# A change to a kernel

A Trainium2 kernel in raw Bass. Each change is traced through the code before it is run; then its result is given, and at the end why.

## The inputs

From the reference program:

~~~python
D_MODEL = 1024
BATCH = 1
SEQ = 1024
DEPTH = 1
DEC_BATCH = 1
DEC_SEQ = 512
PAST_LEN = 128
MIX_WIDTH = D_MODEL
POOL_WIDTH = MIX_WIDTH // 2
HG_WIDTH = MIX_WIDTH - POOL_WIDTH
POOL_WINDOWS = (2, 4, 8, 16)
POOL_GROUPS = len(POOL_WINDOWS)
POOL_GROUP_DIM = POOL_WIDTH // POOL_GROUPS
HG_EXPAND = 128
HG_HEADS = HG_WIDTH // HG_EXPAND
HG_DK = HG_EXPAND
HG_DV = HG_WIDTH // HG_HEADS
CHUNK = 16
IN_COLS = POOL_WIDTH + 5 * HG_WIDTH
N_GROUPS = 4
EXPERTS_PER_GROUP = 8
N_EXPERTS = N_GROUPS * EXPERTS_PER_GROUP
TOP_K = 2
D_EXPERT = D_MODEL // 2
EXPERT_BLOCK = 128
EPS = 1e-6
kernel_name = 'hybrid_pool_hgrn2_hiermoe_encoder'
_drawn_inputs = setup_inputs
def setup_inputs(seed: int = 0) -> dict:
    key = jax.random.key(seed)
    ks = jax.random.split(key, 20)
    def nrm(k, shape, scale):
        return jax.random.normal(k, shape, jnp.float32) * scale
    return {
        'x_prompt': nrm(ks[0], (BATCH, SEQ, D_MODEL), 1.0),
        'x_sample': nrm(ks[1], (DEC_BATCH, DEC_SEQ, D_MODEL), 1.0),
        'w_in': nrm(ks[2], (DEPTH, D_MODEL, IN_COLS), D_MODEL ** -0.5),
        'w_out': nrm(ks[3], (DEPTH, MIX_WIDTH, D_MODEL), MIX_WIDTH ** -0.5),
        'pool_w': nrm(ks[4], (DEPTH, POOL_GROUPS, POOL_GROUP_DIM, POOL_GROUP_DIM), POOL_GROUP_DIM ** -0.5),
        'pool_scale': 1.0 + nrm(ks[5], (DEPTH, POOL_WIDTH), 0.02),
        'hg_lb_fwd': nrm(ks[6], (DEPTH + 1, HG_WIDTH), 0.5),
        'hg_lb_bwd': nrm(ks[7], (DEPTH + 1, HG_WIDTH), 0.5),
        'hg_norm_gain': 1.0 + nrm(ks[8], (DEPTH, HG_DV), 0.02),
        'norm_mix': 1.0 + nrm(ks[9], (DEPTH, D_MODEL), 0.02),
        'norm_ffn': 1.0 + nrm(ks[10], (DEPTH, D_MODEL), 0.02),
        'router_group_w': nrm(ks[11], (DEPTH, D_MODEL, N_GROUPS), D_MODEL ** -0.5),
        'router_group_b': nrm(ks[12], (DEPTH, N_GROUPS), 0.01),
        'router_expert_w': nrm(ks[13], (DEPTH, D_MODEL, N_EXPERTS), D_MODEL ** -0.5),
        'router_expert_b': nrm(ks[14], (DEPTH, N_EXPERTS), 0.01),
        'expert_w1': nrm(ks[15], (DEPTH, N_EXPERTS, D_MODEL, D_EXPERT), D_MODEL ** -0.5),
        'expert_w3': nrm(ks[16], (DEPTH, N_EXPERTS, D_MODEL, D_EXPERT), D_MODEL ** -0.5),
        'expert_w2': nrm(ks[17], (DEPTH, N_EXPERTS, D_EXPERT, D_MODEL), D_EXPERT ** -0.5),
        'norm_final': 1.0 + nrm(ks[18], (D_MODEL,), 0.02),
    }
def setup_inputs(seed=0):
    import zlib
    import numpy as np
    out = dict(_drawn_inputs(seed))
    spreads = {}
    factors = {'pool_scale': 8.324,
     'hg_norm_gain': 11.744,
     'router_group_b': 15.991,
     'router_expert_b': 16.537,
     'norm_final': 8.404,
     'norm_ffn': 3.816}
    for name, (base, spread) in spreads.items():
        noise = np.random.default_rng([zlib.crc32(name.encode()), seed]).standard_normal(out[name].shape)
        drawn = base * np.exp(spread * noise) if base else spread * noise
        out[name] = jnp.asarray(drawn.astype(out[name].dtype))
    for name, factor in factors.items():
        out[name] = (out[name] * factor).astype(out[name].dtype)
    return out
~~~

## The kernel

This version passes the check below. Parts that the changes do not touch are left out, as marked.

~~~python
import concourse.bass as bass
from concourse import mybir
from contextlib import ExitStack
P = 128
D = 1024
KT = D // P
T_PROMPT, T_SAMPLE = 1024, 512
T = T_PROMPT + T_SAMPLE
NT = T // P
GT = 512
NG = T // GT
BG = GT // P
HEADS = 4
SUB = 32
NSUB = P // SUB
WIDTH = 512
Q, FF, FB, OG, VAL = range(5)
SECTION_COLUMN = [1 * WIDTH, 2 * WIDTH, 3 * WIDTH, 5 * WIDTH, 4 * WIDTH]
SECTIONS = len(SECTION_COLUMN)
UNITS = SECTIONS * NG
POOLS = 4
POOL_UNITS = POOLS * NG
WINDOWS = (2, 4, 8, 16)
PAD = 8
POOL_W = T + 4 * PAD
EPS = 1e-6
FWD, BWD = 0, 1
STEPS = [(BWD, 2), (BWD, 1), (BWD, 0), (FWD, 0), (FWD, 1), (FWD, 2)]
NEW_SEQUENCE = {(BWD, 2), (BWD, 1), (FWD, 0), (FWD, 2)}
NS = len(STEPS)
BEFORE, PER_STEP = 3, 2
assert BEFORE + NS * PER_STEP == UNITS
W_LOADS = [(), (0,), (), (1,), (2,), (3, 4)]
N_GROUPS, PER_GROUP = 4, 8
NE = N_GROUPS * PER_GROUP
NLOG = N_GROUPS + NE
FE = 512
FT = FE // P
MAX_BLOCKS = (2 * T + NE * (P - 1)) // P
MIN_BLOCKS = 2 * T // P
SLOTS = MAX_BLOCKS * P
C_MIX, C_SCALE, C_GAIN, C_LB = 0, KT, KT + POOLS, KT + POOLS + 1
C_N = C_LB + 4 * HEADS
R_FFN, R_FINAL, R_BIAS = 0, D, 2 * D
R_N = 2 * D + NLOG
def pool_column(t):
    return PAD + t + (2 * PAD if t >= T_PROMPT else 0)
def static(i, value):
    return isinstance(i, int) and i == value
def trunk_program(nc, x_all, w_in, w_out, pool_w, cols, rows, inv_count, router_w,
                  w1, w3, w2, out):
    f32, i32, u32 = mybir.dt.float32, mybir.dt.int32, mybir.dt.uint32
    ALU, ACT, AX = mybir.AluOpType, mybir.ActivationFunctionType, mybir.AxisListType
    ds = bass.ds
    def scratch(name, shape, dt=f32):
        return nc.dram_tensor(name, shape, dt, kind="Internal").ap()
    u_dram = scratch("u_dram", (HEADS * SECTIONS * P, T))
    mix_dram = scratch("mix_dram", (KT * P, T))
    x1_dram = scratch("x1_dram", (T, D))
    xn_dram = scratch("xn_dram", (T, D))
    y_dram = scratch("y_dram", (SLOTS, D))
    always, mixing = ExitStack(), ExitStack()
    def sb(stack, name, shape, dt=f32):
        return stack.enter_context(nc.sbuf_tensor(name, shape, dt))
    with always:
        def sem(name):
            return always.enter_context(nc.semaphore(name))
        bank = [always.enter_context(nc.psum_tensor(f"bank{i}", [P, 512], f32)) for i in range(8)]
# ... lines 69 to 71 left out
        eps_col = sb(always, "eps_col", [P, 1])
        ss = sb(always, "ss", [P, 2])
        rstd = sb(always, "rstd", [P, 2])
# ... lines 75 to 86 left out
        LW = NSUB * (P + SUB)
# ... lines 88 to 109 left out
        zeros = sb(mixing, "zeros", [P, D])
# ... lines 111 to 115 left out
        mixing.pop_all().close()
        experts, projecting, blockwise = ExitStack(), ExitStack(), ExitStack()
        rowc = sb(experts, "rowc", [P, R_N])
        w1t = sb(experts, "w1t", [P, 2, KT, FE])
        w3t = sb(experts, "w3t", [P, 2, KT, FE])
        w2t = sb(experts, "w2t", [P, 2, FT, D])
        logits = sb(experts, "logits", [P, NT, NLOG])
        gate = sb(experts, "gate", [P, NT, 2])
        slot_of = sb(experts, "slot_of", [P, 2, NT], i32)
        token_of = sb(experts, "token_of", [P, MAX_BLOCKS + 1], i32)
        expert_of = sb(experts, "expert_of", [P, MAX_BLOCKS + 1], i32)
        blocks_over = sb(experts, "blocks_over", [P, 1], i32)
        wout = sb(projecting, "wout", [P, KT, D])
        mixt = sb(projecting, "mixt", [P, 2, KT, P])
# ... lines 130 to 135 left out
        group_rank = sb(blockwise, "group_rank", [P, N_GROUPS])
        expert_rank = sb(blockwise, "expert_rank", [P, NE])
        token_id = sb(blockwise, "token_id", [P, NT])
        lane = sb(blockwise, "lane", [P, P])
        before = sb(blockwise, "before", [P, P])
        masked = sb(blockwise, "masked", [P, NT, NE])
        pick = [sb(blockwise, f"pick{j}", [P, NT, NE]) for j in range(2)]
# ... lines 143 to 146 left out
        offset = sb(blockwise, "offset", [P, NT + 1, NE])
        bcount = sb(blockwise, "bcount", [P, NE])
        bend = sb(blockwise, "bend", [P, NE])
        bcmp = sb(blockwise, "bcmp", [P, (MAX_BLOCKS + 1) * NE])
        bsum = sb(blockwise, "bsum", [P, MAX_BLOCKS + 1])
        where = sb(blockwise, "where", [P, 2, NT])
        whole = sb(blockwise, "whole", [P, 3, 2 * NT], i32)
        parts = sb(blockwise, "parts", [P, 2, 2 * NT])
        hot = sb(blockwise, "hot", [P, 2, P])
        hotb = sb(blockwise, "hotb", [P, 2, MAX_BLOCKS + 1])
        gidx = sb(blockwise, "gidx", [P, 2, 2], i32)
        xg = sb(blockwise, "xg", [P, 2, D])
        xgT = sb(blockwise, "xgT", [P, KT, P])
        sil = sb(blockwise, "sil", [P, FE])
        hid = sb(blockwise, "hid", [P, FE])
        hidT = sb(blockwise, "hidT", [P, FT, P])
        yst = sb(blockwise, "yst", [P, 2, D])
        ya = sb(blockwise, "ya", [P, 2, 2, D])
        blockwise.pop_all().close()
        experts.pop_all().close()
        consts_ready = sem("consts_ready")
        cols_loaded = sem("cols_loaded")
        x_loaded = [sem(f"x_loaded{s}") for s in range(2)]
        y_zeroed = sem("y_zeroed")
        rms_ready = sem("rms_ready")
        rstd_ready = sem("rstd_ready")
        xs_ready = sem("xs_ready")
# ... lines 174 to 227 left out
        hot_ready = sem("hot_ready")
        hot_used = sem("hot_used")
        routed = sem("routed")
        gidx_ready = sem("gidx_ready")
        pool_turn = sem("pool_turn")
        xg_loaded = [sem(f"xg_loaded{s}") for s in range(2)]
# ... lines 234 to 237 left out
        xgT_copied = sem("xgT_copied")
# ... lines 239 to 243 left out
        hidT_copied = sem("hidT_copied")
        y_ready = sem("y_ready")
        y_copied = sem("y_copied")
        y_stored = [sem(f"y_stored{s}") for s in range(2)]
        cidx_ready = sem("cidx_ready")
        pair_loaded = [sem(f"pair_loaded{s}") for s in range(2)]
        xc_loaded = [sem(f"xc_loaded{s}") for s in range(2)]
        sum_ready = sem("sum_ready")
        rms3_ready = sem("rms3_ready")
        out_ready = sem("out_ready")
        out_stored = [sem(f"out_stored{s}") for s in range(2)]
        dve_step = sem("dve_step")
        act_step = sem("act_step")
        pool_step = sem("pool_step")
        PROJ = bank[0:3]
        TK, TV, KV, SC, OUT = bank[3:8]
        MS = TV
        CONSTS = 10
        def ge(eng, s, value):
            if not isinstance(value, int) or value > 0:
                eng.wait_ge(s, value)
        class Chain:
            def __init__(self, eng, s):
                self.eng, self.sem, self.base, self.n, self.off, self.per = eng, s, 0, 0, None, 0
            def value(self):
                return self.base + self.n if self.off is None else self.off * self.per + (self.base + self.n)
            def link(self, ins):
                ins.then_inc(self.sem, 1)
                self.n += 1
                self.eng.wait_ge(self.sem, self.value())
            def start(self):
                self.base, self.n = self.base + self.n, 0
            def enter(self, off, per):
                self.start()
                self.off, self.per = off, per
            def leave(self, iterations):
                assert self.n == self.per, (self.n, self.per)
                self.base, self.n, self.off = self.base + self.per * iterations, 0, None
# ... lines 282 to 293 left out
        def unit_number(h, u):
            return h * UNITS + (POOL_UNITS + u)
        def by_dve(u):
            return u // NG in (Q, OG)
# ... lines 298 to 303 left out
        def _(sp):
            def load_x(t, s):
                sp.dma_start(xin[:, s, :], x_all[ds(t * P, P), :]).then_inc(x_loaded[s], 16)
# ... lines 307 to 329 left out
            def recurrence_loads(h):
                for s in range(3):
                    sp.wait_ge(u_stored[s], h * (16 * SECTIONS) + 16 * SECTIONS)
                for n, (d, g) in enumerate(STEPS):
                    ge(sp, kT_ready, h * NS + (n - 1))
                    for j, sec in enumerate((Q, FF + d, VAL)[:3 if d == BWD else 2]):
                        sp.dma_start(rin[:, n % 2, j, :],
                                     u_dram[ds((h * SECTIONS + sec) * P, P), g * GT:(g + 1) * GT]
                                     ).then_inc(rin_loaded[n % 2], 16)
                    if d == BWD:
                        gg = NG - 1 - g
                        ge(sp, mix_ready, h * NG + (gg + 1 - NG))
                        sp.dma_start(ogate[:, gg, :],
                                     u_dram[ds((h * SECTIONS + OG) * P, P), gg * GT:(gg + 1) * GT]
                                     ).then_inc(ogate_loaded[gg], 16)
                    for sec in (() if isinstance(h, int) and h >= HEADS - 2 else W_LOADS[n]):
                        sp.wait_ge(gemm_done, unit_number(h + 1, (sec + 1) * NG))
                        load_w(h * P + (SECTION_COLUMN[sec] + 2 * P), sec)
            recurrence_loads(0)
            with sp.Fori(1, HEADS - 2) as h:
                recurrence_loads(h)
            recurrence_loads(HEADS - 2)
            recurrence_loads(HEADS - 1)
            sp.wait_ge(y_zeroed, 16)
            for g in range(NG):
                sp.wait_ge(mix_stored[g], 16 * (POOLS + HEADS))
            sp.dma_start(wout[:, :, :], w_out.rearrange("(k p) n -> p k n", p=P)).then_inc(wout_loaded, 16)
            sp.dma_start(rw[:, :, :], router_w.rearrange("(k p) n -> p k n", p=P)).then_inc(wout_loaded, 16)
            sp.dma_start(rowc[:, :], rows).then_inc(wout_loaded, 16)
            def load_tile(t, s):
                sp.dma_start(mixt[:, s, :, :],
                             mix_dram[:, ds(t * P, P)].rearrange("(k p) n -> p k n", p=P)).then_inc(mixt_loaded[s], 16)
                sp.dma_start(xres[:, s, :], x_all[ds(t * P, P), :]).then_inc(xres_loaded[s], 16)
            def store_tile(t, s):
# ... lines 364 to 376 left out
            def load_expert(b, s):
                e = sp.value_load(expert_of[0:1, ds(b, 1)], min_val=0, max_val=NE - 1)
                if not isinstance(b, int):
                    sp.wait_ge(h1_ready, b - 1)
                sp.dma_start(w1t[:, s, :, :], w1[ds(e * D, D), :].rearrange("(k p) n -> p k n", p=P)
                             ).then_inc(w1_loaded[s], 16)
                if not isinstance(b, int):
                    sp.wait_ge(h3_ready, b - 1)
                sp.dma_start(w3t[:, s, :, :], w3[ds(e * D, D), :].rearrange("(k p) n -> p k n", p=P)
                             ).then_inc(w3_loaded[s], 16)
                if not isinstance(b, int):
                    sp.wait_ge(y_ready, 2 * b - 2)
                sp.dma_start(w2t[:, s, :, :], w2[ds(e * FE, FE), :].rearrange("(k p) n -> p k n", p=P)
                             ).then_inc(w2_loaded[s], 16)
# ... lines 391 to 393 left out
                for s in range(2):
                    with sp.If(2 * i + s < used):
                        load_expert(2 * i + s, s)
            def load_x1(t, s):
                if not isinstance(t, int):
                    sp.wait_ge(out_stored[s], 8 * t - 8 * s)
                sp.dma_start(xg[:, s, :], x1_dram[ds(t * P, P), :]).then_inc(xc_loaded[s], 16)
            sp.wait_ge(y_copied, 2 * used)
            load_x1(0, 0)
            load_x1(1, 1)
            with sp.Fori(1, NT // 2) as i:
                for s in range(2):
                    load_x1(2 * i + s, s)
            for s in range(2):
                sp.wait_ge(x1_stored[s], 8 * NT)
                sp.wait_ge(out_stored[s], 8 * NT)
        @block.gpsimd
        def _(pool):
            n = [0]
# ... lines 413 to 475 left out
                      allow_small_or_imprecise_dtypes=True)
            pool.iota(expert_rank[:, :], pattern=[[-1, NE]], base=NE, channel_multiplier=0,
                      allow_small_or_imprecise_dtypes=True)
            pool.iota(token_id[:, :], pattern=[[P, NT]], base=0, channel_multiplier=1,
                      allow_small_or_imprecise_dtypes=True)
            pool.iota(lane[:, :], pattern=[[1, P]], base=0, channel_multiplier=0,
                      allow_small_or_imprecise_dtypes=True)
            pool.affine_select(out=before[:, :], in_=ones[:, :], compare_op=ALU.is_gt, fill=0.0,
                               base=0, pattern=[[1, P]], channel_multiplier=-1).then_inc(ranks_ready, 1)
            pool.wait_ge(routed, 1)
            used = pool.value_load(blocks_over[0:1, 0:1], min_val=0, max_val=MAX_BLOCKS - MIN_BLOCKS) + MIN_BLOCKS
            def gather_rows(b, s):
                pool.wait_ge(gidx_ready, b + 1)
                pool.sem_inc(pool_turn, 1)
                pool.indirect_dma_start(out=xg[:, s, :], out_offset=None, in_=xn_dram[:, :],
                                        in_offset=bass.IndirectOffsetOnAxis(ap=gidx[:, s, 0:1], axis=0)
                                        ).then_inc(xg_loaded[s], 16)
            gather_rows(0, 0)
            gather_rows(1, 1)
            with pool.Fori(1, (MAX_BLOCKS + 1) // 2) as i:
                for s in range(2):
                    with pool.If(2 * i + s < used + 1):
                        gather_rows(2 * i + s, s)
            for s in range(2):
                pool.wait_ge(y_stored[s], 16 * ((used + (1 - s)) >> 1))
            pool.sem_inc(pool_turn, 1)
            def gather_pair(t, s):
                pool.wait_ge(cidx_ready, t + 1)
                pool.sem_inc(pool_turn, 1)
                for j in range(2):
                    pool.indirect_dma_start(out=ya[:, s, j, :], out_offset=None, in_=y_dram[:, :],
                                            in_offset=bass.IndirectOffsetOnAxis(ap=gidx[:, s, j:j + 1], axis=0)
                                            ).then_inc(pair_loaded[s], 16)
            with pool.Fori(0, NT // 2) as i:
                for s in range(2):
                    gather_pair(2 * i + s, s)
            pool.wait_ge(y_zeroed, 16)
        @block.scalar
        def _(act):
            chain = Chain(act, act_step)
            act.wait_ge(cols_loaded, 16)
            act.wait_ge(consts_ready, CONSTS)
            def normalise(t, s, i):
                act.wait_ge(x_loaded[s], i * 16 + 16)
                ge(act, xT_ready, 2 * t - 2)
                chain.link(act.activation(xs[:, s, :], xin[:, s, :], ACT.Square, accum_out=ss[:, s:s + 1]))
                act.activation(ss[:, s:s + 1], ss[:, s:s + 1], ACT.Sqrt, bias=eps_col[:, 0:1],
                               scale=1.0 / D).then_inc(rms_ready, 1)
                act.wait_ge(rstd_ready, t + 1)
                act.activation(xs[:, s, :], xin[:, s, :], ACT.Copy, scale=rstd[:, s:s + 1]).then_inc(xs_ready, 1)
# ... lines 526 to 530 left out
                for s in range(2):
                    normalise(2 * i + s, s, i)
            chain.leave(NT // 2 - 1)
            act.dma_start(y_dram[MIN_BLOCKS * P:SLOTS, :].rearrange("(b p) d -> p b d", p=P),
                          zeros[:, :].unsqueeze(1).to_broadcast([P, MAX_BLOCKS - MIN_BLOCKS, D])
                          ).then_inc(y_zeroed, 16)
            act.wait_ge(lbw_ready, 1)
            act.activation(lbw[:, :, :, :], lbw[:, :, :, :], ACT.Exp).then_inc(lbexp_ready, 1)
            def pool_outputs(c):
                for g in range(NG):
                    act.wait_ge(py_ready, c * NG + g + 1)
                    ge(act, mix_stored[g], 16 * c)
                    act.activation(mixst[:, g, :], bank[3 + g][:, :], ACT.Copy,
                                   scale=colc[:, C_SCALE + c:C_SCALE + c + 1]).then_inc(pmix_ready, 1)
# ... lines 545 to 622 left out
            def square_sum(done, count, x, junk, signal):
                act.wait_ge(done, count)
                chain.link(act.activation(junk, x, ACT.Square, accum_out=ss[:, 0:1]))
                act.activation(ss[:, 1:2], ss[:, 0:1], ACT.Sqrt, bias=eps_col[:, 0:1],
                               scale=1.0 / D).then_inc(signal, 1)
# ... lines 628 to 655 left out
            def copy_xgT(b):
                for half in range(2):
                    act.wait_ge(xgT_ready, 2 * b + (half + 1))
                    act.activation(xgT[:, half * KT // 2:(half + 1) * KT // 2, :],
                                   bank[half][:, :].rearrange("p (k c) -> p k c", c=P),
                                   ACT.Copy).then_inc(xgT_copied, 1)
            def store_y(b, s):
                act.wait_ge(y_copied, 2 * b + 2)
                act.dma_start(y_dram[ds(b * P, P), :], yst[:, s, :]).then_inc(y_stored[s], 16)
            def expert_block(b, s):
                act.wait_ge(h1_ready, b + 1)
                ge(act, hid_ready, b)
                act.activation(sil[:, :], bank[2][:, :], ACT.Silu).then_inc(sil_ready, 1)
                copy_xgT(b + 1)
                if not static(b, 0):
                    store_y(b - 1, 1 - s)
            copy_xgT(0)
            expert_block(0, 0)
            with act.Fori(0, (MAX_BLOCKS - 1) // 2) as i:
                for s in (1, 0):
                    b = 2 * i + (2 - s)
                    with act.If(b < used):
                        expert_block(b, s)
            act.wait_ge(y_copied, 2 * used)
            for s in range(2):
                with act.If(((used + (1 - s)) & 1) < 1):
                    act.dma_start(y_dram[ds((used - 1) * P, P), :], yst[:, s, :]).then_inc(y_stored[s], 16)
            def finish(t, s):
                square_sum(sum_ready, t + 1, xg[:, s, :], ya[:, s, 0, :], rms3_ready)
                act.wait_ge(out_ready, t + 1)
                act.dma_start(out[ds(t * P, P), :], ya[:, s, 1, :]).then_inc(out_stored[s], 16)
            chain.start()
            with act.Fori(0, NT // 2) as i:
                chain.enter(i, 2)
                for s in range(2):
                    finish(2 * i + s, s)
            chain.leave(NT // 2)
        @block.vector
        def _(dve):
            chain = Chain(dve, dve_step)
# ... lines 696 to 754 left out
            def subs(x):
                return x[:, :].rearrange("p (s c) -> p s c", c=SUB)
# ... lines 757 to 912 left out
            BIG = 1.0e30
# ... lines 914 to 955 left out
            link(dve.memset(bcmp[:, 0:NE], 1.0))
            link(dve.tensor_tensor_scan(bend[:, :], bcmp[:, 0:NE], bcount[:, :], 0.0, ALU.mult, ALU.add))
            link(dve.tensor_scalar(blocks_over[:, :], bend[:, NE - 1:NE], -float(MIN_BLOCKS), None, ALU.add))
            nb = MAX_BLOCKS + 1
            bc3 = bcmp[:, :].rearrange("p (b e) -> p b e", e=NE)
            link(dve.tensor_tensor(bc3[:, :, :], bend[:, :].unsqueeze(1).to_broadcast([P, nb, NE]),
                                   lane[:, 0:nb].unsqueeze(2).to_broadcast([P, nb, NE]), ALU.is_le))
# ... lines 963 to 972 left out
                link(dve.tensor_tensor(masked[:, :, :], pick[j][:, :, :], slots[:, :, :], ALU.mult))
                link(dve.tensor_reduce(where[:, j, :], masked[:, :, :], axis=AX.X, op=ALU.add))
            flat = where[:, :, :].rearrange("p j t -> p (j t)")
            link(dve.tensor_copy(slot_of[:, :, :].rearrange("p j t -> p (j t)"), flat))
            link(dve.tensor_copy(whole[:, 0, :], flat))
            link(dve.tensor_single_scalar(whole[:, 1, :], whole[:, 0, :], 7, ALU.logical_shift_right))
            link(dve.tensor_single_scalar(whole[:, 2, :], whole[:, 0, :], P - 1, ALU.bitwise_and))
            link(dve.tensor_copy(parts[:, :, :], whole[:, 1:3, :]))
            for c in range(2 * NT):
                ge(dve, hot_used, c - 1)
                dve.tensor_scalar(hot[:, c % 2, :], lane[:, :], parts[:, 1, c:c + 1], None, ALU.is_equal)
                dve.tensor_scalar(hotb[:, c % 2, :], lane[:, 0:nb], parts[:, 0, c:c + 1],
                                  token_id[:, c % NT:c % NT + 1], ALU.is_equal, ALU.mult).then_inc(hot_ready, 1)
            dve.wait_ge(hot_used, 2 * NT)
            dve.tensor_copy(token_of[:, :], bank[2][:, 0:nb]).then_inc(routed, 1)
            dve.wait_ge(routed, 1)
            used = dve.value_load(blocks_over[0:1, 0:1], min_val=0, max_val=MAX_BLOCKS - MIN_BLOCKS) + MIN_BLOCKS
            def next_rows(b, s):
                if not isinstance(b, int):
                    dve.wait_ge(xg_loaded[s], b * 8 - 8 * s)
                    dve.wait_ge(xgT_ready, 2 * b - 2)
                dve.tensor_copy(gidx[:, s, 0:1], token_of[:, ds(b, 1)]).then_inc(gidx_ready, 1)
            def hidden(b):
                dve.wait_ge(sil_ready, b + 1)
                dve.wait_ge(h3_ready, b + 1)
                ge(dve, hidT_ready, b)
                dve.tensor_tensor(hid[:, :], sil[:, :], bank[3][:, :], ALU.mult).then_inc(hid_ready, 1)
            def copy_hidT(b):
                dve.wait_ge(hidT_ready, b + 1)
                dve.tensor_copy(hidT[:, :, :], bank[4][:, :].rearrange("p (k c) -> p k c", c=P)
                                ).then_inc(hidT_copied, 1)
            def copy_y(b, s):
                if not (isinstance(b, int) and b < 2):
                    dve.wait_ge(y_stored[s], b * 8 - 8 * s)
                for half in range(2):
                    dve.wait_ge(y_ready, 2 * b + (half + 1))
                    dve.tensor_copy(yst[:, s, half * 512:(half + 1) * 512],
                                    bank[5 + half][:, :]).then_inc(y_copied, 1)
            next_rows(0, 0)
            next_rows(1, 1)
            hidden(0)
            def expert_step(b, s):
                next_rows(b + 1, 1 - s)
                copy_hidT(b - 1)
                hidden(b)
                copy_y(b - 1, 1 - s)
            expert_step(1, 1)
            expert_step(2, 0)
            with dve.Fori(1, (MAX_BLOCKS - 1) // 2) as i:
                for s in (1, 0):
                    b = 2 * i + (2 - s)
                    with dve.If(b < used):
                        expert_step(b, s)
            dve.wait_ge(hidT_ready, used)
            dve.tensor_copy(hidT[:, :, :], bank[4][:, :].rearrange("p (k c) -> p k c", c=P)).then_inc(hidT_copied, 1)
            for s in range(2):
                with dve.If(((used + (1 - s)) & 1) < 1):
                    dve.wait_ge(y_stored[s], (used - 1) * 8 - 8 * s)
                    for half in range(2):
                        dve.wait_ge(y_ready, 2 * used - 1 + half)
                        dve.tensor_copy(yst[:, s, half * 512:(half + 1) * 512],
                                        bank[5 + half][:, :]).then_inc(y_copied, 1)
            def pair_rows(t, s):
                if not isinstance(t, int):
                    dve.wait_ge(pair_loaded[s], 16 * t - 16 * s)
                    dve.wait_ge(out_stored[s], 8 * t - 8 * s)
                dve.tensor_copy(gidx[:, s, :], slot_of[:, :, ds(t, 1)].rearrange("p j o -> p (j o)")
                                ).then_inc(cidx_ready, 1)
            def combine(t, s):
                dve.wait_ge(xc_loaded[s], 8 * t + (16 - 8 * s))
                dve.wait_ge(pair_loaded[s], 16 * t + (32 - 16 * s))
                acc = xg[:, s, :]
                g2 = gate[:, ds(t, 1), :].rearrange("p o j -> p (o j)")
                link(dve.scalar_tensor_tensor(out=acc, in0=ya[:, s, 0, :], scalar=g2[:, 0:1], in1=acc,
                                              op0=ALU.mult, op1=ALU.add))
                dve.scalar_tensor_tensor(out=acc, in0=ya[:, s, 1, :], scalar=g2[:, 1:2], in1=acc,
                                         op0=ALU.mult, op1=ALU.add).then_inc(sum_ready, 1)
                dve.wait_ge(rms3_ready, t + 1)
                link(dve.reciprocal(rstd[:, 0:1], ss[:, 1:2]))
                dve.scalar_tensor_tensor(out=ya[:, s, 1, :], in0=acc, scalar=rstd[:, 0:1],
                                         in1=rowc[:, R_FINAL:R_FINAL + D], op0=ALU.mult,
                                         op1=ALU.mult).then_inc(out_ready, 1)
            for s in range(2):
                dve.wait_ge(xg_loaded[s], 16 * ((used + (2 - s)) >> 1))
                pair_rows(s, s)
            chain.start()
            with dve.Fori(0, NT // 2 - 1) as i:
                chain.enter(i, 4)
                for s in range(2):
                    combine(2 * i + s, s)
                    pair_rows(2 * i + (s + 2), s)
            chain.leave(NT // 2 - 1)
            for s in range(2):
                combine(NT - 2 + s, s)
        @block.tensor
        def _(pe):
            pe.wait_ge(consts_ready, CONSTS)
# ... lines 1070 to 1233 left out
            chosen = work[:, :, :].rearrange("p t e -> p (t e)")
            pe.matmul(bank[0][:, 0:NT * NE], before[:, :], chosen, start=True, stop=True)
            pe.matmul(bank[1][:, 0:NT * NE], ones[:, :], chosen, start=True, stop=True).then_inc(count_ready, 1)
            nb = MAX_BLOCKS + 1
            for c in range(2 * NT):
                pe.wait_ge(hot_ready, c + 1)
                pe.matmul(bank[2][:, 0:nb], hot[:, c % 2, :], hotb[:, c % 2, :],
                          start=(c == 0), stop=(c == 2 * NT - 1)).then_inc(hot_used, 1)
            pe.wait_ge(routed, 1)
            used = pe.value_load(blocks_over[0:1, 0:1], min_val=0, max_val=MAX_BLOCKS - MIN_BLOCKS) + MIN_BLOCKS
            def transpose_rows(b, s):
                pe.wait_ge(xg_loaded[s], b * 8 + (16 - 8 * s))
                for half in range(2):
                    ge(pe, xgT_copied, 2 * b + (half - 1))
# ... lines 1248 to 1282 left out
            def expert_step(b, s):
                first_up(b, s)
                transpose_hidden(b - 1)
                second_up(b, s)
                transpose_rows(b + 1, 1 - s)
                down(b - 1, 1 - s)
# ... lines 1289 to 1299 left out
def kernel(**inputs):
# ... lines 1301 to 1325 left out
    args = [nc.dram_tensor(k, v.shape, f32, kind="ExternalInput").ap() for k, v in arrays.items()]
    out = nc.dram_tensor("y", (T, D), f32, kind="ExternalOutput").ap()
# ... lines 1328 to 1331 left out
~~~

## The check

Each version is built for the chip and then run in the instruction-level simulator with its race detector on. The run must end, and the outputs must be finite and agree with the reference within bounds. A version can fail by a data race, a semaphore race, a deadlock, NaN or inf, wrong values, a read of memory that it has not written, or a refusal by the build. The simulator fills memory that was never written with NaN and refuses most reads of bytes that still belong to an earlier tile.

## Change 1, to the kernel above

~~~diff
--- before.py
+++ after.py
@@ -38,7 +38,7 @@
 FT = FE // P
 MAX_BLOCKS = (2 * T + NE * (P - 1)) // P
 MIN_BLOCKS = 2 * T // P
-SLOTS = MAX_BLOCKS * P
+BLOCK_COLUMNS = MAX_BLOCKS + 2
 C_MIX, C_SCALE, C_GAIN, C_LB = 0, KT, KT + POOLS, KT + POOLS + 1
 C_N = C_LB + 4 * HEADS
 R_FFN, R_FINAL, R_BIAS = 0, D, 2 * D
@@ -56,9 +56,8 @@
         return nc.dram_tensor(name, shape, dt, kind="Internal").ap()
     u_dram = scratch("u_dram", (HEADS * SECTIONS * P, T))
     mix_dram = scratch("mix_dram", (KT * P, T))
-    x1_dram = scratch("x1_dram", (T, D))
-    xn_dram = scratch("xn_dram", (T, D))
-    y_dram = scratch("y_dram", (SLOTS, D))
+    x1_dram = scratch("x1_dram", (T + P, D))
+    xn_dram = scratch("xn_dram", (T + P, D))
     always, mixing = ExitStack(), ExitStack()
     def sb(stack, name, shape, dt=f32):
         return stack.enter_context(nc.sbuf_tensor(name, shape, dt))
@@ -116,14 +115,16 @@
         mixing.pop_all().close()
         experts, projecting, blockwise = ExitStack(), ExitStack(), ExitStack()
         rowc = sb(experts, "rowc", [P, R_N])
-        w1t = sb(experts, "w1t", [P, 2, KT, FE])
-        w3t = sb(experts, "w3t", [P, 2, KT, FE])
+        wup = sb(experts, "wup", [P, 2, 2, KT, FE])
+        w1t, w3t = wup[:, :, 0, :, :], wup[:, :, 1, :, :]
+        final = wup[:, :, :, :, :].rearrange("p s w k n -> p (s w k n)")[:, 0:NT * D].rearrange(
+            "p (t d) -> p t d", d=D)
         w2t = sb(experts, "w2t", [P, 2, FT, D])
         logits = sb(experts, "logits", [P, NT, NLOG])
         gate = sb(experts, "gate", [P, NT, 2])
-        slot_of = sb(experts, "slot_of", [P, 2, NT], i32)
-        token_of = sb(experts, "token_of", [P, MAX_BLOCKS + 1], i32)
-        expert_of = sb(experts, "expert_of", [P, MAX_BLOCKS + 1], i32)
+        token_of = sb(experts, "token_of", [P, BLOCK_COLUMNS], i32)
+        gate_of = sb(experts, "gate_of", [P, BLOCK_COLUMNS])
+        expert_of = sb(experts, "expert_of", [P, BLOCK_COLUMNS], i32)
         blocks_over = sb(experts, "blocks_over", [P, 1], i32)
         wout = sb(projecting, "wout", [P, KT, D])
         mixt = sb(projecting, "mixt", [P, 2, KT, P])
@@ -136,6 +137,7 @@
         group_rank = sb(blockwise, "group_rank", [P, N_GROUPS])
         expert_rank = sb(blockwise, "expert_rank", [P, NE])
         token_id = sb(blockwise, "token_id", [P, NT])
+        row_id = sb(blockwise, "row_id", [P, 1])
         lane = sb(blockwise, "lane", [P, P])
         before = sb(blockwise, "before", [P, P])
         masked = sb(blockwise, "masked", [P, NT, NE])
@@ -147,27 +149,30 @@
         offset = sb(blockwise, "offset", [P, NT + 1, NE])
         bcount = sb(blockwise, "bcount", [P, NE])
         bend = sb(blockwise, "bend", [P, NE])
-        bcmp = sb(blockwise, "bcmp", [P, (MAX_BLOCKS + 1) * NE])
-        bsum = sb(blockwise, "bsum", [P, MAX_BLOCKS + 1])
+        bcmp = sb(blockwise, "bcmp", [P, BLOCK_COLUMNS * NE])
+        bsum = sb(blockwise, "bsum", [P, BLOCK_COLUMNS])
         where = sb(blockwise, "where", [P, 2, NT])
         whole = sb(blockwise, "whole", [P, 3, 2 * NT], i32)
         parts = sb(blockwise, "parts", [P, 2, 2 * NT])
         hot = sb(blockwise, "hot", [P, 2, P])
-        hotb = sb(blockwise, "hotb", [P, 2, MAX_BLOCKS + 1])
-        gidx = sb(blockwise, "gidx", [P, 2, 2], i32)
+        hotb = sb(blockwise, "hotb", [P, 2, 2, BLOCK_COLUMNS])
+        slot_free = sb(blockwise, "slot_free", [P, BLOCK_COLUMNS])
+        gidx = sb(blockwise, "gidx", [P, 2], i32)
+        sidx = sb(blockwise, "sidx", [P, 2], i32)
         xg = sb(blockwise, "xg", [P, 2, D])
         xgT = sb(blockwise, "xgT", [P, KT, P])
         sil = sb(blockwise, "sil", [P, FE])
         hid = sb(blockwise, "hid", [P, FE])
         hidT = sb(blockwise, "hidT", [P, FT, P])
         yst = sb(blockwise, "yst", [P, 2, D])
-        ya = sb(blockwise, "ya", [P, 2, 2, D])
+        junk = sb(blockwise, "junk", [P, D])
+        fss = sb(blockwise, "fss", [P, 3, NT])
         blockwise.pop_all().close()
         experts.pop_all().close()
         consts_ready = sem("consts_ready")
         cols_loaded = sem("cols_loaded")
         x_loaded = [sem(f"x_loaded{s}") for s in range(2)]
-        y_zeroed = sem("y_zeroed")
+        tails_zeroed = sem("tails_zeroed")
         rms_ready = sem("rms_ready")
         rstd_ready = sem("rstd_ready")
         xs_ready = sem("xs_ready")
@@ -244,14 +249,12 @@
         hidT_copied = sem("hidT_copied")
         y_ready = sem("y_ready")
         y_copied = sem("y_copied")
-        y_stored = [sem(f"y_stored{s}") for s in range(2)]
-        cidx_ready = sem("cidx_ready")
-        pair_loaded = [sem(f"pair_loaded{s}") for s in range(2)]
-        xc_loaded = [sem(f"xc_loaded{s}") for s in range(2)]
-        sum_ready = sem("sum_ready")
+        y_added = [sem(f"y_added{s}") for s in range(2)]
+        final_loaded = sem("final_loaded")
         rms3_ready = sem("rms3_ready")
+        gain_ready = sem("gain_ready")
         out_ready = sem("out_ready")
-        out_stored = [sem(f"out_stored{s}") for s in range(2)]
+        out_stored = sem("out_stored")
         dve_step = sem("dve_step")
         act_step = sem("act_step")
         pool_step = sem("pool_step")
@@ -350,7 +353,7 @@
                 recurrence_loads(h)
             recurrence_loads(HEADS - 2)
             recurrence_loads(HEADS - 1)
-            sp.wait_ge(y_zeroed, 16)
+            sp.wait_ge(tails_zeroed, 32)
             for g in range(NG):
                 sp.wait_ge(mix_stored[g], 16 * (POOLS + HEADS))
             sp.dma_start(wout[:, :, :], w_out.rearrange("(k p) n -> p k n", p=P)).then_inc(wout_loaded, 16)
@@ -394,19 +397,18 @@
                 for s in range(2):
                     with sp.If(2 * i + s < used):
                         load_expert(2 * i + s, s)
-            def load_x1(t, s):
-                if not isinstance(t, int):
-                    sp.wait_ge(out_stored[s], 8 * t - 8 * s)
-                sp.dma_start(xg[:, s, :], x1_dram[ds(t * P, P), :]).then_inc(xc_loaded[s], 16)
-            sp.wait_ge(y_copied, 2 * used)
-            load_x1(0, 0)
-            load_x1(1, 1)
-            with sp.Fori(1, NT // 2) as i:
-                for s in range(2):
-                    load_x1(2 * i + s, s)
+            for s in range(2):
+                sp.wait_ge(y_added[s], 16 * ((used + (1 - s)) >> 1))
+            for i in range(NT // 2):
+                sp.dma_start(final[:, 2 * i:2 * i + 2, :], x1_dram[2 * i * P:(2 * i + 2) * P, :].rearrange(
+                    "(t p) d -> p t d", p=P)).then_inc(final_loaded, 16)
+            with sp.Fori(0, NT) as t:
+                sp.wait_ge(out_ready, 2 * t + 2)
+                sp.dma_start(out[ds(t * P, P), :], final[:, ds(t, 1), :].rearrange("p o d -> p (o d)")
+                             ).then_inc(out_stored, 16)
             for s in range(2):
                 sp.wait_ge(x1_stored[s], 8 * NT)
-                sp.wait_ge(out_stored[s], 8 * NT)
+            sp.wait_ge(out_stored, 16 * NT)
         @block.gpsimd
         def _(pool):
             n = [0]
@@ -476,9 +478,11 @@
                       allow_small_or_imprecise_dtypes=True)
             pool.iota(expert_rank[:, :], pattern=[[-1, NE]], base=NE, channel_multiplier=0,
                       allow_small_or_imprecise_dtypes=True)
-            pool.iota(token_id[:, :], pattern=[[P, NT]], base=0, channel_multiplier=1,
+            pool.iota(token_id[:, :], pattern=[[P, NT]], base=-T, channel_multiplier=1,
                       allow_small_or_imprecise_dtypes=True)
             pool.iota(lane[:, :], pattern=[[1, P]], base=0, channel_multiplier=0,
+                      allow_small_or_imprecise_dtypes=True)
+            pool.iota(row_id[:, :], pattern=[[0, 1]], base=0, channel_multiplier=1,
                       allow_small_or_imprecise_dtypes=True)
             pool.affine_select(out=before[:, :], in_=ones[:, :], compare_op=ALU.is_gt, fill=0.0,
                                base=0, pattern=[[1, P]], channel_multiplier=-1).then_inc(ranks_ready, 1)
@@ -488,28 +492,34 @@
                 pool.wait_ge(gidx_ready, b + 1)
                 pool.sem_inc(pool_turn, 1)
                 pool.indirect_dma_start(out=xg[:, s, :], out_offset=None, in_=xn_dram[:, :],
-                                        in_offset=bass.IndirectOffsetOnAxis(ap=gidx[:, s, 0:1], axis=0)
+                                        in_offset=bass.IndirectOffsetOnAxis(ap=gidx[:, s:s + 1], axis=0)
                                         ).then_inc(xg_loaded[s], 16)
-            gather_rows(0, 0)
-            gather_rows(1, 1)
-            with pool.Fori(1, (MAX_BLOCKS + 1) // 2) as i:
-                for s in range(2):
-                    with pool.If(2 * i + s < used + 1):
-                        gather_rows(2 * i + s, s)
+            def add_outputs(b, s):
+                pool.wait_ge(y_copied, 2 * b + 2)
+                if not static(b, 0):
+                    pool.wait_ge(y_added[1 - s], 8 * b + (8 * s))
+                pool.sem_inc(pool_turn, 1)
+                pool.indirect_dma_start(out=x1_dram[:, :],
+                                        out_offset=bass.IndirectOffsetOnAxis(ap=sidx[:, s:s + 1], axis=0),
+                                        in_=yst[:, s, :], in_offset=None, compute_op=ALU.add
+                                        ).then_inc(y_added[s], 16)
+            for b in range(3):
+                gather_rows(b, b % 2)
+            gather_rows(3, 1)
+            add_outputs(0, 0)
+            gather_rows(4, 0)
+            add_outputs(1, 1)
+            with pool.Fori(1, (MAX_BLOCKS - 1) // 2) as i:
+                for s in (1, 0):
+                    b = 2 * i + (2 - s)
+                    with pool.If(b < used):
+                        gather_rows(b + 2, s)
+                        add_outputs(b - 1, 1 - s)
             for s in range(2):
-                pool.wait_ge(y_stored[s], 16 * ((used + (1 - s)) >> 1))
-            pool.sem_inc(pool_turn, 1)
-            def gather_pair(t, s):
-                pool.wait_ge(cidx_ready, t + 1)
-                pool.sem_inc(pool_turn, 1)
-                for j in range(2):
-                    pool.indirect_dma_start(out=ya[:, s, j, :], out_offset=None, in_=y_dram[:, :],
-                                            in_offset=bass.IndirectOffsetOnAxis(ap=gidx[:, s, j:j + 1], axis=0)
-                                            ).then_inc(pair_loaded[s], 16)
-            with pool.Fori(0, NT // 2) as i:
-                for s in range(2):
-                    gather_pair(2 * i + s, s)
-            pool.wait_ge(y_zeroed, 16)
+                with pool.If(((used + (1 - s)) & 1) < 1):
+                    add_outputs(used - 1, s)
+            for s in range(2):
+                pool.wait_ge(xg_loaded[s], 16 * ((used + (3 - s)) >> 1))
         @block.scalar
         def _(act):
             chain = Chain(act, act_step)
@@ -531,9 +541,8 @@
                 for s in range(2):
                     normalise(2 * i + s, s, i)
             chain.leave(NT // 2 - 1)
-            act.dma_start(y_dram[MIN_BLOCKS * P:SLOTS, :].rearrange("(b p) d -> p b d", p=P),
-                          zeros[:, :].unsqueeze(1).to_broadcast([P, MAX_BLOCKS - MIN_BLOCKS, D])
-                          ).then_inc(y_zeroed, 16)
+            for x in (x1_dram, xn_dram):
+                act.dma_start(x[T:T + P, :], zeros[:, :]).then_inc(tails_zeroed, 16)
             act.wait_ge(lbw_ready, 1)
             act.activation(lbw[:, :, :, :], lbw[:, :, :, :], ACT.Exp).then_inc(lbexp_ready, 1)
             def pool_outputs(c):
@@ -659,16 +668,11 @@
                     act.activation(xgT[:, half * KT // 2:(half + 1) * KT // 2, :],
                                    bank[half][:, :].rearrange("p (k c) -> p k c", c=P),
                                    ACT.Copy).then_inc(xgT_copied, 1)
-            def store_y(b, s):
-                act.wait_ge(y_copied, 2 * b + 2)
-                act.dma_start(y_dram[ds(b * P, P), :], yst[:, s, :]).then_inc(y_stored[s], 16)
             def expert_block(b, s):
                 act.wait_ge(h1_ready, b + 1)
                 ge(act, hid_ready, b)
                 act.activation(sil[:, :], bank[2][:, :], ACT.Silu).then_inc(sil_ready, 1)
                 copy_xgT(b + 1)
-                if not static(b, 0):
-                    store_y(b - 1, 1 - s)
             copy_xgT(0)
             expert_block(0, 0)
             with act.Fori(0, (MAX_BLOCKS - 1) // 2) as i:
@@ -676,20 +680,16 @@
                     b = 2 * i + (2 - s)
                     with act.If(b < used):
                         expert_block(b, s)
+            chain.start()
             act.wait_ge(y_copied, 2 * used)
-            for s in range(2):
-                with act.If(((used + (1 - s)) & 1) < 1):
-                    act.dma_start(y_dram[ds((used - 1) * P, P), :], yst[:, s, :]).then_inc(y_stored[s], 16)
-            def finish(t, s):
-                square_sum(sum_ready, t + 1, xg[:, s, :], ya[:, s, 0, :], rms3_ready)
-                act.wait_ge(out_ready, t + 1)
-                act.dma_start(out[ds(t * P, P), :], ya[:, s, 1, :]).then_inc(out_stored[s], 16)
-            chain.start()
-            with act.Fori(0, NT // 2) as i:
-                chain.enter(i, 2)
-                for s in range(2):
-                    finish(2 * i + s, s)
-            chain.leave(NT // 2)
+            with act.Fori(0, NT) as t:
+                chain.enter(t, 1)
+                act.wait_ge(final_loaded, ((t >> 1) * 16) + 16)
+                chain.link(act.activation(junk[:, :], final[:, ds(t, 1), :].rearrange("p o d -> p (o d)"), ACT.Square,
+                                          accum_out=fss[:, 0, ds(t, 1)]))
+                act.activation(fss[:, 1, ds(t, 1)], fss[:, 0, ds(t, 1)], ACT.Sqrt, bias=eps_col[:, 0:1],
+                               scale=1.0 / D).then_inc(rms3_ready, 1)
+            chain.leave(NT)
         @block.vector
         def _(dve):
             chain = Chain(dve, dve_step)
@@ -956,7 +956,7 @@
             link(dve.memset(bcmp[:, 0:NE], 1.0))
             link(dve.tensor_tensor_scan(bend[:, :], bcmp[:, 0:NE], bcount[:, :], 0.0, ALU.mult, ALU.add))
             link(dve.tensor_scalar(blocks_over[:, :], bend[:, NE - 1:NE], -float(MIN_BLOCKS), None, ALU.add))
-            nb = MAX_BLOCKS + 1
+            nb = BLOCK_COLUMNS
             bc3 = bcmp[:, :].rearrange("p (b e) -> p b e", e=NE)
             link(dve.tensor_tensor(bc3[:, :, :], bend[:, :].unsqueeze(1).to_broadcast([P, nb, NE]),
                                    lane[:, 0:nb].unsqueeze(2).to_broadcast([P, nb, NE]), ALU.is_le))
@@ -973,25 +973,31 @@
                 link(dve.tensor_tensor(masked[:, :, :], pick[j][:, :, :], slots[:, :, :], ALU.mult))
                 link(dve.tensor_reduce(where[:, j, :], masked[:, :, :], axis=AX.X, op=ALU.add))
             flat = where[:, :, :].rearrange("p j t -> p (j t)")
-            link(dve.tensor_copy(slot_of[:, :, :].rearrange("p j t -> p (j t)"), flat))
             link(dve.tensor_copy(whole[:, 0, :], flat))
             link(dve.tensor_single_scalar(whole[:, 1, :], whole[:, 0, :], 7, ALU.logical_shift_right))
             link(dve.tensor_single_scalar(whole[:, 2, :], whole[:, 0, :], P - 1, ALU.bitwise_and))
             link(dve.tensor_copy(parts[:, :, :], whole[:, 1:3, :]))
             for c in range(2 * NT):
                 ge(dve, hot_used, c - 1)
+                j, t = divmod(c, NT)
                 dve.tensor_scalar(hot[:, c % 2, :], lane[:, :], parts[:, 1, c:c + 1], None, ALU.is_equal)
-                dve.tensor_scalar(hotb[:, c % 2, :], lane[:, 0:nb], parts[:, 0, c:c + 1],
-                                  token_id[:, c % NT:c % NT + 1], ALU.is_equal, ALU.mult).then_inc(hot_ready, 1)
+                dve.tensor_scalar(hotb[:, c % 2, 0, :], lane[:, 0:nb], parts[:, 0, c:c + 1],
+                                  token_id[:, t:t + 1], ALU.is_equal, ALU.mult)
+                dve.tensor_scalar(hotb[:, c % 2, 1, :], lane[:, 0:nb], parts[:, 0, c:c + 1],
+                                  gate[:, t, j:j + 1], ALU.is_equal, ALU.mult).then_inc(hot_ready, 1)
             dve.wait_ge(hot_used, 2 * NT)
-            dve.tensor_copy(token_of[:, :], bank[2][:, 0:nb]).then_inc(routed, 1)
+            link(dve.tensor_scalar(slot_free[:, :], bank[2][:, 0:nb], 0.0, row_id[:, 0:1], ALU.is_equal, ALU.mult))
+            link(dve.scalar_tensor_tensor(out=slot_free[:, :], in0=bank[2][:, 0:nb], scalar=float(T),
+                                          in1=slot_free[:, :], op0=ALU.add, op1=ALU.add))
+            dve.tensor_copy(gate_of[:, :], bank[2][:, nb:2 * nb])
+            dve.tensor_copy(token_of[:, :], slot_free[:, :]).then_inc(routed, 1)
             dve.wait_ge(routed, 1)
             used = dve.value_load(blocks_over[0:1, 0:1], min_val=0, max_val=MAX_BLOCKS - MIN_BLOCKS) + MIN_BLOCKS
             def next_rows(b, s):
-                if not isinstance(b, int):
+                if not (isinstance(b, int) and b < 2):
                     dve.wait_ge(xg_loaded[s], b * 8 - 8 * s)
                     dve.wait_ge(xgT_ready, 2 * b - 2)
-                dve.tensor_copy(gidx[:, s, 0:1], token_of[:, ds(b, 1)]).then_inc(gidx_ready, 1)
+                dve.tensor_copy(gidx[:, s:s + 1], token_of[:, ds(b, 1)]).then_inc(gidx_ready, 1)
             def hidden(b):
                 dve.wait_ge(sil_ready, b + 1)
                 dve.wait_ge(h3_ready, b + 1)
@@ -1003,16 +1009,18 @@
                                 ).then_inc(hidT_copied, 1)
             def copy_y(b, s):
                 if not (isinstance(b, int) and b < 2):
-                    dve.wait_ge(y_stored[s], b * 8 - 8 * s)
+                    dve.wait_ge(y_added[s], b * 8 - 8 * s)
+                dve.tensor_copy(sidx[:, s:s + 1], token_of[:, ds(b, 1)])
                 for half in range(2):
                     dve.wait_ge(y_ready, 2 * b + (half + 1))
-                    dve.tensor_copy(yst[:, s, half * 512:(half + 1) * 512],
-                                    bank[5 + half][:, :]).then_inc(y_copied, 1)
+                    dve.tensor_scalar(yst[:, s, half * 512:(half + 1) * 512], bank[5 + half][:, :],
+                                      gate_of[:, ds(b, 1)], None, ALU.mult).then_inc(y_copied, 1)
             next_rows(0, 0)
             next_rows(1, 1)
+            next_rows(2, 0)
             hidden(0)
             def expert_step(b, s):
-                next_rows(b + 1, 1 - s)
+                next_rows(b + 2, s)
                 copy_hidT(b - 1)
                 hidden(b)
                 copy_y(b - 1, 1 - s)
@@ -1027,43 +1035,22 @@
             dve.tensor_copy(hidT[:, :, :], bank[4][:, :].rearrange("p (k c) -> p k c", c=P)).then_inc(hidT_copied, 1)
             for s in range(2):
                 with dve.If(((used + (1 - s)) & 1) < 1):
-                    dve.wait_ge(y_stored[s], (used - 1) * 8 - 8 * s)
-                    for half in range(2):
-                        dve.wait_ge(y_ready, 2 * used - 1 + half)
-                        dve.tensor_copy(yst[:, s, half * 512:(half + 1) * 512],
-                                        bank[5 + half][:, :]).then_inc(y_copied, 1)
-            def pair_rows(t, s):
-                if not isinstance(t, int):
-                    dve.wait_ge(pair_loaded[s], 16 * t - 16 * s)
-                    dve.wait_ge(out_stored[s], 8 * t - 8 * s)
-                dve.tensor_copy(gidx[:, s, :], slot_of[:, :, ds(t, 1)].rearrange("p j o -> p (j o)")
-                                ).then_inc(cidx_ready, 1)
-            def combine(t, s):
-                dve.wait_ge(xc_loaded[s], 8 * t + (16 - 8 * s))
-                dve.wait_ge(pair_loaded[s], 16 * t + (32 - 16 * s))
-                acc = xg[:, s, :]
-                g2 = gate[:, ds(t, 1), :].rearrange("p o j -> p (o j)")
-                link(dve.scalar_tensor_tensor(out=acc, in0=ya[:, s, 0, :], scalar=g2[:, 0:1], in1=acc,
-                                              op0=ALU.mult, op1=ALU.add))
-                dve.scalar_tensor_tensor(out=acc, in0=ya[:, s, 1, :], scalar=g2[:, 1:2], in1=acc,
-                                         op0=ALU.mult, op1=ALU.add).then_inc(sum_ready, 1)
+                    copy_y(used - 1, s)
+            dve.wait_ge(xgT_copied, 2 * used + 2)
+            for half in range(2):
+                dve.tensor_copy(bank[half][:, :], rowc[:, R_FINAL + half * 512:R_FINAL + (half + 1) * 512]
+                                ).then_inc(gain_ready, 1)
+            dve.wait_ge(gain_ready, 2)
+            chain.start()
+            with dve.Fori(0, NT) as t:
+                chain.enter(t, 1)
                 dve.wait_ge(rms3_ready, t + 1)
-                link(dve.reciprocal(rstd[:, 0:1], ss[:, 1:2]))
-                dve.scalar_tensor_tensor(out=ya[:, s, 1, :], in0=acc, scalar=rstd[:, 0:1],
-                                         in1=rowc[:, R_FINAL:R_FINAL + D], op0=ALU.mult,
-                                         op1=ALU.mult).then_inc(out_ready, 1)
-            for s in range(2):
-                dve.wait_ge(xg_loaded[s], 16 * ((used + (2 - s)) >> 1))
-                pair_rows(s, s)
-            chain.start()
-            with dve.Fori(0, NT // 2 - 1) as i:
-                chain.enter(i, 4)
-                for s in range(2):
-                    combine(2 * i + s, s)
-                    pair_rows(2 * i + (s + 2), s)
-            chain.leave(NT // 2 - 1)
-            for s in range(2):
-                combine(NT - 2 + s, s)
+                link(dve.reciprocal(fss[:, 2, ds(t, 1)], fss[:, 1, ds(t, 1)]))
+                for half in range(2):
+                    x = final[:, ds(t, 1), half * 512:(half + 1) * 512].rearrange("p o d -> p (o d)")
+                    dve.scalar_tensor_tensor(out=x, in0=x, scalar=fss[:, 2, ds(t, 1)], in1=bank[half][:, :],
+                                             op0=ALU.mult, op1=ALU.mult).then_inc(out_ready, 1)
+            chain.leave(NT)
         @block.tensor
         def _(pe):
             pe.wait_ge(consts_ready, CONSTS)
@@ -1234,10 +1221,10 @@
             chosen = work[:, :, :].rearrange("p t e -> p (t e)")
             pe.matmul(bank[0][:, 0:NT * NE], before[:, :], chosen, start=True, stop=True)
             pe.matmul(bank[1][:, 0:NT * NE], ones[:, :], chosen, start=True, stop=True).then_inc(count_ready, 1)
-            nb = MAX_BLOCKS + 1
+            nb = BLOCK_COLUMNS
             for c in range(2 * NT):
                 pe.wait_ge(hot_ready, c + 1)
-                pe.matmul(bank[2][:, 0:nb], hot[:, c % 2, :], hotb[:, c % 2, :],
+                pe.matmul(bank[2][:, 0:2 * nb], hot[:, c % 2, :], hotb[:, c % 2, :, :].rearrange("p j b -> p (j b)"),
                           start=(c == 0), stop=(c == 2 * NT - 1)).then_inc(hot_used, 1)
             pe.wait_ge(routed, 1)
             used = pe.value_load(blocks_over[0:1, 0:1], min_val=0, max_val=MAX_BLOCKS - MIN_BLOCKS) + MIN_BLOCKS
~~~

### Trace

1. The hunks in order.
- Constants: `SLOTS` goes and `BLOCK_COLUMNS = MAX_BLOCKS + 2` comes. MAX_BLOCKS = (3072 + 32*127)//128 = 7136//128 = 55, so BLOCK_COLUMNS = 57; MIN_BLOCKS = 24.
- DRAM: `y_dram` goes; `x1_dram` and `xn_dram` gain 128 tail rows.
- SBUF: `wup` holds w1t and w3t and is viewed as `final`; `gate_of`, `row_id`, `slot_free`, `sidx`, `junk`, `fss` are new; `ya` and `slot_of` go.
- Semaphores: `tails_zeroed`, `y_added[2]`, `final_loaded`, `gain_ready`, and a single `out_stored`.
- SP: waits on the tails, loads `final`, stores the output.
- Pool: token ids based at -T, `row_id`, gathers two blocks ahead, scatter-add into x1_dram.
- ACT: zeroes the tails, drops store_y, takes the final square sums.
- DVE: a second half of hotb, token_of and gate_of, copy_y with the gate, the final norm through banks 0 and 1.
- PE: the routing matmul widens to 2*57 = 114 columns.

2. Space. Per partition `wup` is 2*2*8*512*4 = 65536 bytes, the same as w1t plus w3t. `final` needs 12*1024 = 12288 elements of 16384, so it fits. `ya` freed 16384 bytes and `junk` takes 4096; the rest is hundreds of bytes. SBUF use falls. The view `p s w k n -> p (s w k n)` is contiguous.

3. Tails. ACT writes x1_dram[1536:1664] and xn_dram[1536:1664] from `zeros`, [128, 1024], each +16. SP waits for 32 before the wout load. Do the Pool accesses to tails follow? Pool waits `routed`, which follows the router, which needs SP's `wout` and `rw` loads, issued after that wait. `zeros` closes with `mixing`, and `projecting`'s tensors reuse its bytes. The old code guarded the same reader with the same SP wait before the first experts load, and the new value 32 is the total of two DMAs, so both have landed.

4. Token routing. A slot taken by token t gets t-1536 (negative, never 0) through hot^T hotb; an empty slot gets 0. `slot_free` = (bank==0)*row_id; then bank + T + slot_free: token t for a taken slot, 1536+p for an empty one. All indices in a scatter are thus distinct: the tokens of one expert's block differ, because the two picks of one token go to different experts, and padding rows are 1536..1663, one per partition. This meets the rule of unique indices in one scatter. Columns used..56 are empty and give tail rows. Values are exact in fp32. Operand order of `scalar_tensor_tensor`: (in0 op0 scalar) op1 in1, correct; one PSUM tensor input only.

5. Ordering of that DVE block. link waits after each op. `gate_of` copy has no increment, but the next op carries `routed`, and DVE waits `routed`. Does routed from the later instruction cover `gate_of`? The later reader is on the same engine (copy_y), after a wait for a later same-engine op's completion; the skill states ScalarE/VectorE/GpSimdE queues are strict FIFO. The increment of the later op fires at its completion, behind the earlier one. The first hotb write likewise lacks an increment; the old `hot` write before it relied on the increment of the following op in the passing code, so the form is one the second hotb write keeps. The PE reads both after hot_ready.
`gate[:, t, j:j+1]` is a [P,1] fp32 slice, with the same dtype as parts. Is gate finished by this time? Its writer is in left-out lines; the old reader was combine, far later on DVE. The routing lines left out compute gate beside pick on DVE presumably; the printed lines do not settle the writer. The array `parts` chain has many links after the picks, so an earlier DVE write without its own link would be complete behind them.

6. PSUM bank 2: 114 columns*4 = 456 bytes, within one 2 KiB bank. start at c = 0, one group, all columns. PE's later first_up presumably writes bank 2 after `routed`; the bank is read by DVE before `routed` increments. Closed: token_of copy is queued behind the gate_of copy, and PE waits `routed`.

7. expert_of with 57 columns: bsum, bcmp all use nb = 57; the compare against lane[:,0:57]. bend <= b gives the count of experts; beyond used it reaches 32, beyond NE-1 if not clamped, but load_expert only takes b < used. The lines between are left out.

8. Gathers. Pool order: gather 0, 1, 2, 3, add 0, gather 4, add 1, then loop i=1..26, s=1 then 0: b = 2i+1, 2i+2; i=1: b=3: gather 5 into slot 1, add 2 from slot 0. Slot of b+2 equals s: 5%2 = 1, good. Last b = 54: gather 56, column 56 of 57, in range. The total is gathers 0..used+1.
gidx_ready sequence on DVE: next_rows 0, 1, 2 ahead of hidden(0); expert_step(1,1) makes 3, step 2 makes 4. next_rows(2,0): b=2 so waits xg_loaded[0] >= 16 and xgT_ready >= 2. Good: gather 0 done with its index, and block 0 transposed. next_rows(3,1): 24-8 = 16 for slot 1, xgT_ready >= 4: transposes of block 1. On PE the order is presumably transpose_rows(0), first_up(0), second_up(0), transpose_rows(1), with lines left out; in expert_step(1) PE does first_up(1), transpose_hidden(0), second_up(1), transpose_rows(2), down(0).
Is there a cycle? DVE at expert_step(1) waits for xgT_ready 4, i.e. block 1 transposed, which needs xgT_copied 2b+half-1 = 1, 2: copies of block 0 on ACT; ACT does copy_xgT(0), expert_block(0): silu after h1_ready 1, then copy_xgT(1). Transposing block 1 needs no hidden(1). But DVE had hidden(0) before, so PE needs nothing more. copy_hidT(0) follows after. Closed, provided PE transposes block 1 before waiting hidT_copied, which expert_step's order shows.
Middle: DVE step b waits xgT_ready 2b+2, i.e. block b transposed, done in PE step b-1 after second_up(b-1). In PE step b-1, transpose_hidden(b-2) needs hid_ready b-1 = hidden(b-2), DVE step b-2. PE's `down(b-2)` is after. Good. transpose_rows(b) needs xgT_copied for b-1, which ACT does in expert_block(b-2) after sil(b-2). Good.

9. Pool against this. In trip b Pool does gather b+2, waits gidx_ready b+3, then add b-1, waits y_copied 2b. DVE step b: next_rows(b+2), then copy_y(b-1), which waits y_added[1-s] >= (b-1)*8-8*(1-s). For b=3: copy_y(2,0): y_added[0] >= 16: add 0 done. Pool did add 0 after gather 3. Gather 3 is issued after next_rows(3) in DVE step 1; add 0 needs copy_y(0), also step 1. Order matches DVE. Next, xg_loaded wait for next_rows(5,1) in step 3: 32 → gathers 1 and 3 finished. Fine.
Prolog: Pool gather_rows(2) before gather 3, both waits reached in order. Static b in add_outputs(1,1): y_added[0] >= 8+8 = 16, add 0 complete. add 2 (s=0): y_added[1] >= 16. add 3 (s=1): y_added[0] >= 24+8 = 32. Each scatter-add waits for the previous one, as accumulation needs.

10. Is the xg overwrite safe? gather b+2 comes after gidx_ready b+3, signalled behind DVE's wait xgT_ready 2b+2, transposes of block b finished reading. The gidx slot was read by gather b, complete. `sidx` is overwritten in copy_y(b) after y_added[s] covers add b-2. Its write has no increment but is followed by y_copied ops; Pool waits 2b+2. For b = 0 and 1 there is no previous reader.

11. Semaphore races: y_added[s] has one add at a time; y_copied counts by DVE only. Final counts: used blocks; slot 0 gets (used+1)>>1, slot 1 used>>1. SP waits 16*((used+1-s)>>1). Pool's last: slot s with ((used+1-s)&1)<1: s=0 for used odd; used-1 even, slot 0. Right. Inside add_outputs(used-1,0): y_added[1] >= 8*(used-1): used=25: 192 = 12*16; right. For s=1, used=24: y_added[0] >= 8*23+8 = 192 = 12*16. Right.
DVE's copy_y(used-1, s) has `isinstance(b,int)` false: y_added[s] >= 8b-8s: used=25: 192 on slot 0, twelve adds (0..22), right. y_ready 2b+1, 2b+2 equals the old values.
Pool's tail: xg_loaded[s] >= 16*((used+3-s)>>1): gathers used+2: slot 0 (used+3)>>1, slot 1 (used+2)>>1. Right. pool_turn is incremented on the Pool without a printed waiter; counts only.

12. PE transpose_rows(b+1) up to b = used-1 consumes block `used`; gather used+1 is never transposed. DVE waits for next_rows(used+1) (step used-1): xgT_ready 2*used, blocks through used-1. Fine. ACT copies through block `used`: xgT_copied reaches 2*used+2. This is what DVE waits for before writing banks 0 and 1. PE writes to those banks ended by then (the last transpose precedes its copy). PE's other use of banks 0 and 1 is transposes only; banks 2..6 serve the rest as far as the printed lines show (`down` uses 5 and 6).

13. `final` over wup: SP loads after y_added totals. Every PE read of w1t and w3t for b < used precedes y. Y_copied(used-1) follows down(used-1), which follows PE's first_up and second_up of every block in FIFO order. SP's own weight DMAs landed, since PE waited for them. SP only loads b < used, so none is outstanding. w2t is separate. SP's x1_dram reads follow all adds: 16*totals. The initial x1_dram rows by store_tile: must precede the adds. add_outputs is on Pool after routed; x1_stored wait by SP comes at the very end in the printed lines. Is the x1 store complete before the first add? xn_dram is gathered by Pool, so something left out orders xn stores to Pool. For x1_dram, the old reader was SP's load_x1, without an x1 wait in its printed lines, and SP's end wait x1_stored 8*NT = 96 = 6 tiles*16 per slot. x1_stored[s] may count one DMA per tile, so another semaphore counts xn or both stores share a semaphore: 2 DMAs per tile would give 16*NT. So x1_stored counts a single store per tile. Who waits for it before the adds?
store_tile's lines 364 to 376 and 391 to 393 are left out, as are `residual` and `sum_outputs`. The tile's reuse of its two buffers would wait x1_stored for all but the last two tiles. For the last two, tiles 10 and 11, nothing printed orders their x1 store with Pool's first scatter-add. SP's closing `sp.wait_ge(x1_stored[s], 8 * NT)` stands after everything, which suggests no earlier full wait on SP.

14. Could another chain cover it? Pool's add 0 waits y_copied 2, thus PE block 0, thus SP's w1 loads, issued after the tile stores on SP's queue. In the old code the SP read x1_dram after `sp.wait_ge(y_copied, 2 * used)` with no printed wait on x1_stored before it, and it passed under the race detector; so an ordering that carries the x1 stores into y_copied, or onto SP, must exist. If it was on SP itself, SP's wait before load_expert would carry to Pool through the w1 loads issued after it; a wait in the left-out 391 to 393 after the first two experts is reached only later. The old path through y_copied can equally come from ACT or DVE waits at tile ends. The printed lines show no failing pair here.

15. Finals. ACT: final_loaded one semaphore for six DMAs, all in flight, waits 16*(t>>1)+16. SP issues six loads back to back, each adding 16 in up to sixteen independent parts. Wait 16 at t=0 can be met by increments from load 1 while load 0 is unfinished. The skill's DMA page states exactly this: two DMAs in flight sharing one semaphore let `wait sem ≥ 16·(k+1)` pass before DMA k has fully landed. Nothing between the loads waits: the lines are `for i in range(NT // 2): sp.dma_start(...).then_inc(final_loaded, 16)`. For t = 0..9 the wait is an intermediate total that different increments can meet; only 96 is safe.

16. Do the old forms share it? `wout_loaded` takes three loads, with the waiters unseen; rin_loaded splits by slot and waits for kT_ready between. The per-slot pairs elsewhere avoid intermediate totals. So final_loaded is the first such wait among the changed lines.

17. Remaining places. out_stored has several stores in flight but is waited only at its total 16*NT = 192. out_ready is 2 per tile, wait 2t+2, DVE only. DVE's read of `final` relies on rms3_ready t+1 from ACT, itself behind final_loaded, so it inherits the fault. fss is written per column; ACT's Sqrt reads after the link. rowc's gain in PSUM is fp32, gain_ready 2; legal.

18. Weighing: the routing, gathers, scatter-adds and counts agree. The certain defect is `final_loaded`: a wait for 16 to 80 that increments of later loads can meet, in every run, since all six loads are issued unordered. The x1_dram store order is possible but rests on unseen lines and comes as second. The forecast is a semaphore race at the first `act.wait_ge(final_loaded, ...)`.

Verdict before the run: it fails with a semaphore race (chance of passing: 12 in 100).

### Result

The version failed with a semaphore race.

~~~text
SemaphoreRace: Activation (I-5927) waits for semaphore $202 final_loaded >= 16, which can be met by SP (I-493) (incremented it to 16) and also by SP (I-498) (incremented it to 96): on hardware the wait may pass after either.
~~~

## Trying a fix

Step 15 found it: Activation's wait for `final_loaded` >= 16 can be met by SP I-493 or by I-498, whose increment reaches 96, among six unordered loads. Each load needs its own semaphore; ACT's loop must then unroll, since a Python list needs a static index.

~~~diff
--- before.py
+++ after.py
@@ -251,5 +251,5 @@
         y_copied = sem("y_copied")
         y_added = [sem(f"y_added{s}") for s in range(2)]
-        final_loaded = sem("final_loaded")
+        final_loaded = [sem(f"final_loaded{i}") for i in range(NT // 2)]
         rms3_ready = sem("rms3_ready")
         gain_ready = sem("gain_ready")
@@ -402,5 +402,5 @@
             for i in range(NT // 2):
                 sp.dma_start(final[:, 2 * i:2 * i + 2, :], x1_dram[2 * i * P:(2 * i + 2) * P, :].rearrange(
-                    "(t p) d -> p t d", p=P)).then_inc(final_loaded, 16)
+                    "(t p) d -> p t d", p=P)).then_inc(final_loaded[i], 16)
             with sp.Fori(0, NT) as t:
                 sp.wait_ge(out_ready, 2 * t + 2)
@@ -683,12 +683,10 @@
             chain.start()
             act.wait_ge(y_copied, 2 * used)
-            with act.Fori(0, NT) as t:
-                chain.enter(t, 1)
-                act.wait_ge(final_loaded, ((t >> 1) * 16) + 16)
+            for t in range(NT):
+                act.wait_ge(final_loaded[t // 2], 16)
                 chain.link(act.activation(junk[:, :], final[:, ds(t, 1), :].rearrange("p o d -> p (o d)"), ACT.Square,
                                           accum_out=fss[:, 0, ds(t, 1)]))
                 act.activation(fss[:, 1, ds(t, 1)], fss[:, 0, ds(t, 1)], ACT.Sqrt, bias=eps_col[:, 0:1],
                                scale=1.0 / D).then_inc(rms3_ready, 1)
-            chain.leave(NT)
         @block.vector
         def _(dve):
~~~

Each semaphore now receives one load's 16, so a wait for 16 covers exactly the two tiles read next. Five semaphores are added, but the change had cut twelve to seven in this group, so the total returns to that of the passing kernel. Unrolled, the chain counts from its static base. The remaining risk is a hidden second fault, above all the x1 stores against the first scatter-add, whose ordering rests on left-out lines. Chance of passing: 80 in 100.

The patched version passed the check.

The run confirms the repair, though not on a chip. It cures the fault: each wait now counts one load in full, and ACT's work can still overlap later loads. It gives up ACT's `Fori`. "Each load needs its own semaphore" is false: a wait for the total, 96, would also do, and ACT's loop could then have stayed a `Fori`. The x1 store order rests on left-out lines.

## Why change 1 failed

The Trainium skill's DMA page gives the rule: a DMA's engines add to its semaphore independently, so while several loads are in flight, a shared count below their total does not tell which load has landed. Before the change, `xc_loaded[s]` had one load in flight per slot, the next waiting for `out_stored[s]`. A chip could be harmed: that page reports stale partitions observed on trn2. Here ACT could square old `wup` bytes.

The trace in hindsight. The forecast before the run was right, and step 15 decided it.

Step 12 is false where it says "PE's other use of banks 0 and 1 is transposes only": the printed routing matmuls also write `bank[0]` and `bank[1]`, before `count_ready`. Its conclusion about the final gain stands.

Steps 5 (writer of `gate`), 8 (PE waits), 13 and 14 (x1 stores) rested on left-out lines or a guess. The second doubt, the x1 store order, lies in lines that the repair does not touch. The patched version ran through without complaint, and the lines that order it stay unseen.

To carry over. When a change lets several DMAs add to one semaphore, check each wait for less than the total: every increment that it does not count must be ordered after the wait, or after the increments that it counts. If one is not, order it so, give each DMA its own semaphore, or wait for the total.
